# A change to a kernel

A Trainium2 kernel in Tile. Each change is traced through the code before it is run; then its result is given, and at the end why.

## The inputs

From the reference program:

~~~python
D_MODEL = 1024
BATCH = 1
SEQ = 512
DEPTH = 1
DEC_BATCH = 8
DEC_SEQ = 8
PAST_LEN = 4096
PAGE_SIZE = 128
N_META = 16
CHUNK = 64
CONV_W = 4
RMS_EPS = 1e-6
GDN_HEADS = 4
GDN_DK = 128
GDN_DV = 128
GDN_WIDTH = GDN_HEADS * GDN_DV
GDN_CONV_DIM = GDN_HEADS * (2 * GDN_DK + GDN_DV)
MLSTM_HEADS = 4
MLSTM_DK = 128
MLSTM_DV = 128
MLSTM_WIDTH = MLSTM_HEADS * MLSTM_DV
MLSTM_CONV_DIM = 2 * MLSTM_HEADS * MLSTM_DK
IN_SPLITS = (GDN_HEADS * GDN_DK, GDN_HEADS * GDN_DK, GDN_HEADS * GDN_DV, GDN_HEADS, GDN_HEADS, GDN_HEADS * GDN_DV,
             MLSTM_HEADS * MLSTM_DK, MLSTM_HEADS * MLSTM_DK, MLSTM_HEADS * MLSTM_DV, MLSTM_HEADS, MLSTM_HEADS, MLSTM_HEADS * MLSTM_DV,
             D_MODEL, D_MODEL)
N_IN = 2 * (GDN_HEADS * (2 * GDN_DK + 2 * GDN_DV + 2)) + 2 * D_MODEL
PEER_HEADS = 8
N_KEYS = 128
N_EXPERTS = N_KEYS * N_KEYS
PEER_TOPK = 16
PEER_DQ = 256
KEY_HALF = PEER_DQ // 2
PEER_BLOCK = 128
kernel_name = 'hybrid_gdn_mlstm_peer_step'
~~~

The reference program's inputs, by name, type and shape:

~~~text
x_prompt: float32 [1, 512, 1024]
x_sample: float32 [8, 8, 1024]
state_gdn_S: float32 [1, 8, 4, 128, 128]
state_gdn_conv: float32 [1, 8, 3, 1536]
state_mlstm_C: float32 [1, 8, 4, 128, 128]
state_mlstm_n: float32 [1, 8, 4, 128]
state_mlstm_m: float32 [1, 8, 4]
state_mlstm_conv: float32 [1, 8, 3, 1024]
meta_tokens: float32 [16, 1024]
norm_mix: float32 [1, 1024]
w_in: float32 [1, 1024, 6160]
conv_gdn: float32 [1, 4, 1536]
gdn_a_log: float32 [1, 4]
gdn_dt_bias: float32 [1, 4]
gdn_out_norm: float32 [1, 128]
conv_mlstm: float32 [1, 4, 1024]
mlstm_i_bias: float32 [1, 4]
mlstm_f_bias: float32 [1, 4]
mlstm_out_norm: float32 [1, 4, 128]
w_branch: float32 [1, 1024, 1024]
w_out: float32 [1, 1024, 1024]
norm_ffn: float32 [1, 1024]
peer_w_query: float32 [1, 1024, 2048]
peer_sub_keys: float32 [1, 8, 2, 128, 128]
peer_u: float32 [1, 16384, 1024]
peer_v: float32 [1, 16384, 1024]
norm_final: float32 [1024]
~~~

## The kernel

This version passes the check below. Parts that the changes do not touch are left out, as marked.

~~~python
from collections import deque
from contextlib import ExitStack
import numpy as np
import concourse.bass as bass
import concourse.tile as tile
from concourse import mybir
F32 = mybir.dt.float32
F32R = mybir.dt.float32r
BF = mybir.dt.bfloat16
F16 = mybir.dt.float16
I32 = mybir.dt.int32
U32 = mybir.dt.uint32
# ... lines 13 to 18 left out
P = 128
D = 1024
KC = D // P
NMETA = 16
LP = 528
NB, LS = 8, 8
T = LP + NB * LS
HT = T // 2
H = 4
DK = 128
BLK = [(0, 16), (16, 128), (144, 128), (272, 128), (400, 128), (528, 64)]
NBL = len(BLK)
EPS = 1e-6
NEG = -1e30
SC = DK ** -0.5
EXT = 3 + LP + NB * (LS + 3)
NT = T - NMETA
PH = 8
NK = 128
TOPK = 16
SEG = [(256, NT - 256), (0, 256)]
NX = 64
XG = P // NX
XK = PH * TOPK // XG
NROW = 2 * (PH * TOPK + XK)
# ... lines 44 to 50 stand in the diff
NCAND = 8 * TOPK + 8
JG = 8
WB = 4
KEEP = 16
OLD = 11
GL = 16
NP = NK // 2
HALF, SCAT = 4.17, 0.9
WL, MUL = 1.14, 0.95
GU, GV = 1.2, 1.22
GQ0, GQ1, GQ2, GTAIL = 1.35, 2.3, 1.8, 10
def consts():
    s = np.arange(P)[:, None]
    c = np.arange(P)[None, :]
    f = {}
    f["ident"] = np.eye(P)
    f["ones"] = np.ones((P, P))
    f["iota"] = np.broadcast_to(np.arange(P)[None, :], (P, P))
    f["maskp"] = np.where(s <= c, 0.0, NEG)
    smp = (s // LS == c // LS) & (s <= c)
# ... lines 71 to 73 left out
    f["blks"] = ((s // LS == c // LS) & (s < 64) & (c < 64)) * 1.0
# ... lines 75 to 84 left out
    for k, v in f.items():
        cols[k] = (o, v.shape[1])
        o += v.shape[1]
# ... lines 88 to 105 left out
class Net:
    def __init__(self, tc, I, O, dbg=None):
        self.tc, self.nc, self.I, self.O, self.dbg = tc, tc.nc, I, O, dbg or {}
        self.Sg = self.Cm = None
    def pool(self, name, bufs=1, **kw):
        return self.tc.tile_pool(name=name, bufs=bufs, **kw)
    def split(self, hi, lo, src, eng=None):
        self.last_hi = self.nc.scalar.activation(hi, src, AF.Copy)
        self.last_lo = (eng or self.nc.vector).tensor_sub(lo, src, hi.bitcast(F32))
    def mm3(self, out, wh, wl, xh, xl, start, stop):
        mm = self.nc.tensor.matmul
        mm(out, wh, xh, start=start, stop=False)
        mm(out, wh, xl, start=False, stop=False)
        self.last_mm = mm(out, wl, xh, start=False, stop=stop)
    def weights(self, src, n=KC, lo=None, pool=None):
        nc = self.nc
        raw = self.wraw.tile([P, n, P], F32, name="wr", tag="wr")
        self.last_raw = nc.sync.dma_start(raw, src)
# ... lines 124 to 127 left out
    def rsqrt(self, v, work, tags=("rsq", "rst"), behind=None, **kw):
        nc = self.nc
        r = work.tile(list(v.shape), F32, name="rsq", tag=tags[0], **kw)
        t = work.tile(list(v.shape), F32, name="rst", tag=tags[1], **kw)
        root = nc.scalar.activation(r, v, AF.Sqrt)
        if behind is not None:
            self.after(root, behind)
# ... lines 135 to 137 left out
        nc.vector.tensor_scalar(t, t, -0.5, 1.5, op0=ALU.mult, op1=ALU.add)
        nc.vector.tensor_mul(v, r, t)
    def rms_row(self, src, n, ps, pss, work):
        nc = self.nc
        row = ps.tile([1, 512], F32, name="rmsrow", tag="rmsbc")
        for k in range(KC):
            self.rms_add(row[:, :n], src[k], k, work)
        col = pss.tile([P, 8], F32, name="rmscol", tag="rmscol")
        t = ps.tile([P, 512], F32, name="rmsbc", tag="rmsbc")
        return self.rms_end(row[:, :n], n, col, t, work)
    def rms_add(self, row, src, k, work, bufs=2):
        nc = self.nc
        if k == 0:
            self.sqs = q = work.tile(list(src.shape), F32, name="rmssum", tag="rmssum", bufs=1)
        else:
            q = work.tile(list(src.shape), F32, name="rmssq", tag="rmssq", bufs=bufs)
        nc.scalar.activation(q, src, AF.Square)
# ... lines 155 to 157 left out
        if k >= n:
            self.last_mm = nc.tensor.matmul(row, self.c("ones")[:, :1], q if k > n else self.sqs, start=k == n, stop=k == KC - 1)
    def rms_end(self, row, n, col, t, work):
# ... lines 161 to 163 left out
        rw = work.tile([1, n], F32, name="rmsrw", tag="rmsrw")
# ... lines 165 to 169 left out
        return self.rms_cols(col, t, [min(P, n - b * P) for b in range(nb)], work)
    def rms_cols(self, col, t, ws, work):
        nc = self.nc
        nb = len(ws)
        r = work.tile([P, nb], F32, name="rmsr")
        nf = sum(w == P for w in ws)
        if nf < nb:
            nc.vector.memset(r, 1.0)
            w = ws[nf]
            nc.vector.tensor_scalar(r[:w, nf:], col[:w, nf:], 1.0 / D, EPS, op0=ALU.mult, op1=ALU.add)
        nc.vector.tensor_scalar(r[:, :nf], col[:, :nf], 1.0 / D, EPS, op0=ALU.mult, op1=ALU.add)
        self.rsqrt(r, work)
        for b, w in enumerate(ws):
            nc.tensor.matmul(t[:, b * P:b * P + w], r[:w, b:b + 1].to_broadcast([w, P]), self.c("ident")[:w, :w],
# ... lines 184 to 191 left out
    def build(self):
        tc, nc, I, O = self.tc, self.nc, self.I, self.O
        self.right = ExitStack()
        with self.pool("const") as cp, self.pool("wraw", 3) as self.wraw, self.pool("whl", 2) as self.whl, \
# ... lines 196 to 200 left out
            self.yd = self.dp.tile([P, KC, ND], F32, name="yd")
            with self.pool("const1") as c1, self.pool("xn") as self.xp:
                self.cst = c1.tile([P, CST.shape[1] - C0], F32, name="cst")
                self.lvl = c1.tile([P, LVL.shape[1]], U8, name="lvl")
                self.par = c1.tile([P, NPAR - PAR0], F32, name="par")
                self.mixers()
            with self.pool("y") as yp:
                self.xt = [yp.tile([P, D], F32, name=f"xt{x}") for x in range(2)]
                self.yt = [yp.tile([P, D], F32, name=f"yt{x}") for x in range(2)]
                self.gi = [yp.tile([P, 3, n], I32, name=f"gi{x}") for x, n in enumerate((PH * TOPK, XK))]
                self.ga = [yp.tile([P, n], F32, name=f"ga{x}") for x, n in enumerate((PH * TOPK, XK))]
                with self.pool("x2") as xp:
                    self.x2h = [xp.tile([P, NT], F32R, name=f"x2h{k}") for k in range(KC)]
                    self.x2l = [xp.tile([P, NT], F32R, name=f"x2l{k}") for k in range(KC)]
                    self.merge()
                    self.scored()
                    self.first = len(nc.cur_bb.bb.instructions)
                    self.hidden()
                self.experts()
                self.right.close()
                self.in_order(self.first)
    def in_order(self, first):
        last = {}
        for i in self.nc.cur_bb.bb.instructions[first:]:
# ... lines 225 to 232 left out
    def first_chunks(self):
        nc, I = self.nc, self.I
# ... lines 235 to 237 left out
        with self.pool("nin", 1) as wp, self.pool("ninw", 3) as w2:
            one = wp.tile([P, 1], F32, name="one")
            nc.vector.memset(one, 1.0)
            nc.scalar.activation(one, one, AF.Copy)
# ... lines 242 to 246 left out
            for k in range(KC):
                g = self.p("norm_mix")[:, k:k + 1]
                nc.scalar.activation(self.xnh[k], x[k], AF.Copy, scale=g)
                nc.vector.scalar_tensor_tensor(self.xnl[k], x[k], g, self.xnh[k].bitcast(F32), op0=ALU.mult, op1=ALU.subtract)
# ... lines 251 to 263 left out
            nc.vector.tensor_scalar(v, v, 1.0 / D, EPS, op0=ALU.mult, op1=ALU.add)
            self.rsqrt(v, wp)
            for b0 in range(0, nb, 4):
                t = self.pmx.tile([P, 512], F32, name="rmsbc", tag="mx")
                m = min(512, T - b0 * P)
                for o in range(0, m, P):
                    n = min(P, m - o)
                    b = b0 + o // P
                    nc.tensor.matmul(t[:, o:o + n], v[:n, b:b + 1].to_broadcast([n, P]), self.c("ident")[:n, :n], start=True, stop=True)
                nc.scalar.activation(self.rb[:, b0 * P:b0 * P + m], t[:, :m], AF.Copy)
        return acc
    def masks(self):
        w = LVL.shape[1] // 4
        for j in range(4):
            t = self.wk.tile([P, T], F32, name="och", tag="och", bufs=3)
            self.nc.sync.dma_start(t[:, :w], self.I["lvl"][:, j * w:(j + 1) * w])
            self.nc.gpsimd.tensor_copy(self.lvl[:, j * w:(j + 1) * w], t[:, :w])
    def in_chunk(self, i, w=None, o=0):
# ... lines 282 to 284 left out
        for k in range(KC):
            for j in range(2):
                sl = slice(o + j * n, o + (j + 1) * n)
                self.mm3(ps[j][:, :n], wh[:, k, :], wl[:, k, :], self.xnh[k][:, sl], self.xnl[k][:, sl], k == 0, k == KC - 1)
        return ps
    def conv_chunk(self, i, g, h, sq=None, ps=None):
        nc = self.nc
        ps = ps or self.in_chunk(i)
        ext = self.wk.tile([P, EXT], F32, name="ext", tag="ext", bufs=2)
# ... lines 294 to 305 left out
        ct = self.wk.tile([P, EXT], F32, name="cvt", tag="cvt", bufs=2)
# ... lines 307 to 315 left out
        if sq is not None:
            s = self.wk.tile([P, T], F32, name="sqc", tag="cvt", bufs=2)
            nc.scalar.activation(s, out, AF.Square)
            for j in range(2):
                sl = slice(j * HT, (j + 1) * HT)
# ... lines 321 to 324 left out
    def load(self, g, bi, name, bufs=2):
        s0, n = BLK[bi]
# ... lines 327 to 329 left out
    def scalars(self):
# ... lines 331 to 338 left out
        for j in range(2):
            sl = slice(j * HT, (j + 1) * HT)
# ... lines 341 to 345 left out
        for bi, (s0, n) in enumerate(BLK):
            nc.tensor.transpose(pst[:n, bi, :], row[:, s0:s0 + n], self.c("ident")[:16, :16])
        sc = cp.tile([P, NBL, 16], F32, name="sc")
# ... lines 349 to 374 left out
        sp = t("sp", 8)
        nc.vector.scalar_tensor_tensor(sp, q, 2.0, tt, op0=ALU.mult, op1=ALU.add)
# ... lines 377 to 410 left out
        for dst, src in ((lf, gl[:, :, 4:8]), (li, logi)):
# ... lines 412 to 429 left out
        for bi, (s0, n) in enumerate(BLK):
# ... lines 431 to 434 left out
        for lo, hi, sel in ((0, 1, "selm"), (1, 5, "selp"), (5, 6, "sels")):
# ... lines 436 to 485 left out
    def bc(self, rows, r, bi, name):
        s0, n = BLK[bi]
# ... lines 488 to 495 left out
    def ck(self, name, shape, bufs=2, dt=F32):
        if name in ("kbg", "ofin", "on", "osq", "Z", "dl"):
            bufs = 1
        return self.ckp.tile(shape, dt, name=name, tag=name, bufs=bufs)
# ... lines 500 to 509 left out
    def finish(self, on, bi, gate, out):
        s0, n = BLK[bi]
# ... lines 512 to 518 left out
    def gdn_block(self, bi):
        nc = self.nc
        mm = nc.tensor.matmul
        s0, n = BLK[bi]
        sl = slice(0, n)
        samp = bi == NBL - 1
        first = bi == 0
        k4, v4 = self.load(1, bi, "k4"), self.load(2, bi, "v4")
        if not first:
            q4, gate = self.load(0, bi, "q4"), self.load(6, bi, "gate", 1)
# ... lines 529 to 562 left out
            py = self.pmx.tile([P, H, P], F32, name="py", tag="mx")
# ... lines 564 to 613 left out
        else:
            S = self.Sg
            for h in range(H):
                mm(pu[:n, h, :], Y[:n, h, :n], vb[:n, h, :], start=True, stop=first)
                if not first:
                    mm(pu[:n, h, :], wT[:, h, :n], S[:, h, :], start=False, stop=True)
            nc.vector.tensor_copy(dl[:n], pu[:n])
            for h in range(H if not first else 0):
                mm(po[:n, h, :], qd[:, h, :n], S[:, h, :], start=True, stop=False)
                mm(po[:n, h, :], at[:n, h, :n], dl[:n, h, :], start=False, stop=True)
            pS = self.pmx.tile([P, H, P], F32, name="pS", tag="mx")
            for h in range(H):
                mm(pS[:, h, :], ke[:n, h, :], dl[:n, h, :], start=True, stop=True)
            Sn = self.Sg = self.ck("S", [P, H, P])
            if first:
                nc.vector.tensor_copy(Sn, pS)
            else:
                nc.vector.tensor_tensor(Sn, S, self.colb(self.eGe[:, bi, :], P), op=ALU.mult)
                nc.vector.tensor_tensor(Sn, Sn, pS, op=ALU.add)
            if bi == NBL - 2:
                nc.sync.dma_start(self.O["p_S"], Sn)
            if first:
# ... lines 636 to 639 left out
        nc.vector.tensor_reduce(ss[:n], sq[:n], axis=AX.X, op=ALU.add)
        nc.vector.tensor_scalar(ss[:n], ss[:n], 1.0 / DK, EPS, op0=ALU.mult, op1=ALU.add)
        self.rsqrt(ss[:n], self.ckp)
        on = self.ck("on", [P, H, P])
        nc.vector.tensor_tensor(on[:n], po[:n], self.colb(ss, n), op=ALU.mult)
        self.finish(on, bi, gate, self.spo[0])
    def masked(self, x, tag):
        t = self.ck(tag, [P, NB, 64])
        self.nc.gpsimd.tensor_tensor(t, x[:, None, :].to_broadcast([P, NB, 64]),
                                     self.c("bmask").rearrange("p (b c) -> p b c", b=NB), op=ALU.mult)
        return t
    def samp_state(self, S, k, v, ge, out, w=P):
        nc = self.nc
        vm = self.ck("vm", [64, NB, P + 1], bufs=1)
        nc.vector.tensor_tensor(vm[:, :, :w], v[:, None, :].to_broadcast([64, NB, w]),
                                self.c("ind64x8")[:64, :, None].to_broadcast([64, NB, w]), op=ALU.mult)
        nc.vector.tensor_tensor(S, S, ge[:, :, None].to_broadcast([P, NB, w]), op=ALU.mult)
        g = 512 // w
        for b in range(0, NB, g):
# ... lines 659 to 662 left out
            nc.vector.tensor_tensor(S[:, b:b + g_, :], S[:, b:b + g_, :], pv, op=ALU.add)
        nc.sync.dma_start(out, S)
    def ml_block(self, bi):
        nc = self.nc
        mm = nc.tensor.matmul
        s0, n = BLK[bi]
        sl = slice(0, n)
        samp = bi == NBL - 1
        first = bi == 0
        k4, v4 = self.load(4, bi, "k4"), self.load(5, bi, "v4")
        W = P + 1
        if not first:
            q4, gate = self.load(3, bi, "q4"), self.load(7, bi, "gate", 1)
# ... lines 676 to 678 left out
            for h in range(H):
                mm(pk[:n, h, :n], k4[:, h, sl], q4[:, h, sl], start=True, stop=True)
            at = self.ck("at", [P, H, P])
            nc.vector.scalar_tensor_tensor(at[:n, :, :n], pk[:n, :, :n], SC, d[:n, :, :n], op0=ALU.mult, op1=ALU.mult)
        pt = self.tok(k4, sl, n)
        kw = self.ck("ke", [P, H, P])
        nc.vector.tensor_tensor(kw[:n], pt[:n], self.colb(self.wk_[:, bi, :], n), op=ALU.mult)
        pt = self.tok(v4, sl, n)
        va = self.ck("vb", [P, H, W])
        nc.gpsimd.memset(va[:, :, P:], 1.0)
        nc.scalar.activation(va[:n, :, :P], pt[:n], AF.Copy)
        if not first:
            qs = self.bc(self.rowd, 12, bi, "kb")
            nc.vector.tensor_tensor(qs[:, :, :n], q4[:, :, sl], qs[:, :, :n], op=ALU.mult)
            pn = [self.pmx.tile([P, 2, W], F32, name=f"pn{j}", tag="mx") for j in range(2)]
        if samp:
            for h in range(H):
                C = self.ck("Ss", [P, NB, W], bufs=2)
# ... lines 697 to 699 left out
                for b in range(NB):
                    mm(o, qm[:, b, :], C[:, b, :], start=b == 0, stop=False)
                mm(o, at[:n, h, :n], va[:n, h, :], start=False, stop=True)
                self.samp_state(C, kw[:n, h, :], va[:n, h, :], self.sdec[:, h, :], self.O["s_C"][h], w=W)
        else:
            C = self.Cm
            for h in range(H if not first else 0):
                o = pn[h // 2][:n, h % 2, :]
                mm(o, qs[:, h, :n], C[:, h, :], start=True, stop=False)
                mm(o, at[:n, h, :n], va[:n, h, :], start=False, stop=True)
            Cn = self.Cm = self.ck("S", [P, H, W])
            if not first:
                nc.vector.tensor_tensor(Cn, C, self.colb(self.dec[:, bi, :], P, W), op=ALU.mult)
            for j in range(2):
                pC = self.pmx.tile([P, 2, W], F32, name="pC", tag="mx")
                for h in (2 * j, 2 * j + 1):
                    mm(pC[:, h % 2, :], kw[:n, h, :], va[:n, h, :], start=True, stop=True)
                cj = Cn[:, 2 * j:2 * j + 2, :]
                if first:
                    nc.vector.tensor_copy(cj, pC)
                else:
                    nc.vector.tensor_tensor(cj, cj, pC, op=ALU.add)
            if bi == NBL - 2:
                nc.sync.dma_start(self.O["p_C"], Cn)
            if first:
# ... lines 725 to 733 left out
        nc.vector.tensor_reduce(ss[:n], sq[:n], axis=AX.X, op=ALU.add)
        nc.vector.tensor_mul(ss[:n], ss[:n], rd[:n])
        nc.vector.tensor_mul(ss[:n], ss[:n], rd[:n])
        nc.vector.tensor_scalar(ss[:n], ss[:n], 1.0 / DK, EPS, op0=ALU.mult, op1=ALU.add)
        self.rsqrt(ss[:n], self.ckp)
        nc.vector.tensor_mul(ss[:n], ss[:n], rd[:n])
        on = self.ck("on", [P, H, P])
        for j in range(2):
            nc.vector.tensor_tensor(on[:n, 2 * j:2 * j + 2, :], pn[j][:n, :, :P],
                                    ss[:n, 2 * j:2 * j + 2, None].to_broadcast([n, 2, P]), op=ALU.mult)
        self.finish(on, bi, gate, self.spo[1])
    def gate_chunk(self, i, g, h, func=None, gain=None):
# ... lines 746 to 749 left out
        out = self.wk.tile([P, T], F32, name="och", tag="och", bufs=3)[:, :2 * n]
        for j in range(2):
            sl = slice(j * n, (j + 1) * n)
            nc.vector.tensor_mul(out[:, sl], ps[j][:, :n], self.rb[:, o + j * n:o + (j + 1) * n])
# ... lines 754 to 758 left out
    def mixers(self):
        tc, nc, I, O = self.tc, self.nc, self.I, self.O
        with self.pool("col") as self.colp, self.pool("wk") as self.wk, \
                self.pool("pacc", 4, space=PSUM) as self.pacc, self.pool("pmx", 4, space=PSUM) as self.pmx, ExitStack() as ck:
            acc = self.first_chunks()
            self.ckp = ck.enter_context(self.pool("ck"))
# ... lines 765 to 774 left out
            rows = self.colp.tile([2 * H, T], F32, name="l2rows", tag="rows", bufs=2)
            nc.sync.dma_start(rows, self.l2d)
            self.rsqrt(rows, self.wk, ("cvt", "cvt"), bufs=2)
            nc.vector.tensor_scalar(rows[:H], rows[:H], SC, None, op0=ALU.mult)
            self.l2n = self.dp.tile([2 * H, T], F32, name="l2n")
            nc.sync.dma_start(self.l2n, rows)
# ... lines 781 to 798 left out
    def branches(self):
        nc = self.nc
        op = self.right.enter_context(self.pool("oT", side="right"))
        self.o = oh, ol = [], []
        for c in range(KC):
            t = op.tile([P, NT], F32, name="oraw", tag="ld", bufs=3)
            nc.sync.dma_start(t, self.spo[c // H][:, c % H, NMETA:])
            oh.append(op.tile([P, NT], F32R, name=f"oh{c}"))
            ol.append(op.tile([P, NT], F32R, name=f"ol{c}"))
            self.split(oh[c], ol[c], t)
    def merge(self):
        tc, nc, I = self.tc, self.nc, self.I
        oh, ol = self.o
        with self.pool("mg") as mp, self.pool("mw", 2) as wp, \
                self.pool("mps", 4, space=PSUM) as ps, self.pool("mps2", 1, space=PSUM) as ps2, self.pool("mps3", 1, space=PSUM) as ps3:
            mh = [mp.tile([P, NT], F32R, name=f"mh{c}") for c in range(KC)]
            ml = [mp.tile([P, NT], F32R, name=f"ml{c}") for c in range(KC)]
            for d in range(KC):
                wh, wl = self.weights(I["w_br"][d])
                sg = []
                for g in range(2):
                    t = wp.tile([P, NT], F32, name=f"sg{g}", tag=f"sg{g}")
                    nc.sync.dma_start(t, self.spl[8 + 2 * g + d // H][:, d % H, NMETA:])
                    sg.append(t)
                for o, w in SEG:
                    pa = [ps.tile([P, 512], F32, name="pbr", tag="ps") for _ in range(2)]
# ... lines 825 to 833 left out
            self.right.close()
            yp = self.right.enter_context(self.pool("yacc", side="right"))
            self.y = [yp.tile([P, NT], F32, name=f"y{k}") for k in range(KC)]
            for o, w in SEG:
                for e in range(KC):
                    x = wp.tile([P, NT], F32, name="xr", tag="ld")
# ... lines 840 to 844 left out
                    nc.vector.tensor_tensor(self.y[e][:, o:o + w], x[:, :w], po[:, :w], op=ALU.add)
                self.norm(o, w, "norm_ffn", self.ffn_sink(o, w, ps3, wp), ps2, ps2, wp)
            for k in range(KC):
                nc.sync.dma_start(self.yd[:, k, :], self.y[k][:, :ND])
            self.right.close()
# ... lines 850 to 856 left out
    def ffn_sink(self, o, w, ps, wp):
        nc = self.nc
        hold = {}
        if o + w == NT:
            nc.gpsimd.memset(self.yt[1], 0.0)
        def sink(k, t):
            self.split(self.x2h[k][:, o:o + w], self.x2l[k][:, o:o + w], t)
            if o + w == NT:
                for x, (dst, v, a) in enumerate(((self.xt, t, w - NG), (self.yt, self.y[k], ND))):
                    if k % 2 == 0:
                        hold[x] = ps.tile([P, 2, 2, P], F32, name=f"xtp{x}", tag=f"xtp{x}")
                    m = P if x == 0 else NX
                    nc.tensor.transpose(hold[x][:, 0, k % 2, :], v[:, a + NX:], self.c("ident"))
                    u = v[:, a:a + NX]
                    if x == 0:
                        u = wp.tile([P, P], F32, name="xnr", tag="xnr")
                        nc.scalar.activation(u.rearrange("p (a b) -> p a b", b=NX), v[:, None, a:a + NX].to_broadcast([P, XG, NX]), AF.Copy)
                    nc.tensor.transpose(hold[x][:m, 1, k % 2, :], u, self.c("ident"))
                    if k % 2:
                        for z, n in enumerate((P, m)):
                            nc.scalar.activation(dst[z][:n, (k - 1) * P:(k + 1) * P], hold[x][:n, z].rearrange("p a b -> p (a b)"), AF.Copy)
        return sink
    def top16(self, n, work, *rows):
        v = self.nc.vector
        ts = [work.tile([P, src.shape[-1]], F32, name="mr", tag=f"mr{src.shape[-1]}") for src, _, _ in rows]
        for src, sv, si in rows:
            v.max(sv[:n, 0:8], src)
        for src, sv, si in rows:
            v.max_index(si[:n, 0:8], sv[:n, 0:8], src)
        for t, (src, sv, si) in zip(ts, rows):
            v.match_replace(t[:n], sv[:n, 0:8], src, NEG)
        for t, (src, sv, si) in zip(ts, rows):
            v.max(sv[:n, 8:16], t[:n])
        for t, (src, sv, si) in zip(ts, rows):
            v.max_index(si[:n, 8:16], sv[:n, 8:16], t[:n])
# ... lines 892 to 898 stand in the diff
        rp = self.rp = self.tmp.enter_context(self.pool("rt", 1))
        self.iob = rp.tile([P, NK], F16, name="iob")
        nc.vector.tensor_copy(self.iob, self.c("iota"))
        self.idb = rp.tile([P, P], BF, name="idb")
        nc.vector.tensor_copy(self.idb, self.c("ident"))
        self.io16 = rp.tile([P, TOPK, TOPK], BF, name="io16")
        nc.vector.tensor_copy(self.io16, self.c("iota")[:, :TOPK, None].to_broadcast([P, TOPK, TOPK]))
        self.sv = rp.tile([P, nblk, PH, 2, TOPK], F32, name="sv")
        self.si = rp.tile([P, nblk, PH, 2, TOPK], U32, name="si")
# ... lines 908 to 937 stand in the diff
                if o == 0:
                    for s in range(3):
                        self.fetch(s)
                        self.hi(s)
# ... lines 942 to 967 stand in the diff
        a, r, t = small("ra"), small("rb"), small("rt")
        nc.vector.tensor_copy(a[:n], au[:n])
        nc.vector.tensor_copy(r[:n], bu[:n])
# ... lines 971 to 1010 stand in the diff
        nc, ps = self.nc, self.ps
        t0, n = self.blks[b]
        i, j, g = self.sel[b]
        pg = ps.tile([P, 4, P], F32, name="ptg", tag="ps")
        pt = [pg[:, x].bitcast(BF) for x in (1, 2)]
        for p, v in zip(pt, (i, j)):
            nc.tensor.transpose(p[:, :n], v[:n], self.idb[:n, :n])
        pg = pg[:, 0]
        nc.tensor.transpose(pg[:, :n], g[:n], self.c("ident")[:n, :n])
        self.sel[b] = (*pt, pg)
    def taken(self, b):
# ... lines 1022 to 1028 stand in the diff
        gs = self.wp.tile([P, P], F32, name="gs", tag="gs")
        nc.vector.tensor_scalar(gs[:, :n], g[:, :n], GSC, None, op0=ALU.mult)
        nc.vector.tensor_copy(self.ijg[:, 2, sl], gs[:, :n])
        nc.vector.tensor_sub(self.glo[:, sl], gs[:, :n], self.ijg[:, 2, sl])
        self.spread(t0 // TG)
        yield 1.3
    def spread(self, q):
        if q in self.rep:
            return
        r = self.rep[q] = self.wp.tile([P, 3, TG, 8], F16, name="rep8", tag="rep8")
        self.nc.scalar.activation(r, self.ijg[:, :, q * TG:(q + 1) * TG, None].to_broadcast([P, 3, TG, 8]), AF.Copy)
    def onehots(self, q, last):
        nc = self.nc
        N8, E8 = NK // 8, 8
        if not last:
            self.spread(q + 1)
        r = self.rep[q]
        io = self.iob.rearrange("p (n e) -> p n e", e=E8)[:, None].to_broadcast([P, TG, N8, E8])
        oh = [self.wp.tile([P, TG, N8, E8], F16, name=f"oh{x}", tag=f"oh{x}") for x in range(4)]
        def rb(x):
            return r[:, x, :, None, :].to_broadcast([P, TG, N8, E8])
        nc.vector.tensor_tensor(oh[1], io, rb(1), op=ALU.is_equal)
        yield 0.61
        nc.vector.tensor_tensor(oh[0], io, rb(0), op=ALU.is_equal)
        yield 0.61
# ... lines 1054 to 1056 left out
        yield 0.65
    def scaled(self, q, oh):
        for t in range(TG):
            c = q * TG + t
            self.nc.scalar.activation(oh[3][:, t], oh[1][:, t], AF.Copy, scale=self.glo[:, c:c + 1])
    def scatter(self, q, oh):
        nc = self.nc
        self.credit += SCAT
        if q % 2 == 0:
            self.st = self.wp.tile([P, NK, TB], F32, name="wst", tag="wst")
        st = self.st
        pws = []
        for t4 in range(TG // 4):
            pw = self.ps.tile([P, 4, NK], F32, name="pw", tag="ps")
            for u in range(4):
                t = t4 * 4 + u
                for x in range(2):
                    nc.tensor.matmul(pw[:, u, :], oh[0][:, t], oh[2 + x][:, t], start=x == 0, stop=x == 1)
            pws.append(pw)
        self.later(1, self.stored, q, st, pws)
    def stored(self, q, st, pws):
        nc = self.nc
        for t4, pw in enumerate(pws):
            o = q % 2 * TG + t4 * 4
            nc.scalar.activation(st[:, :, o:o + 4], pw.rearrange("p t j -> p j t"), AF.Copy, scale=1.0 / GSC)
        if q % 2:
            nc.sync.dma_start(self.wd[q // 2], st)
    def route(self):
# ... lines 1085 to 1107 stand in the diff
                    yield from self.onehots(q, q == q1 - 1)
                    hot = self.half
        b = hots()
        for x in selects():
            yield x
            while (y := next(b)) > 0:
                yield y
        yield from b
    def gather_begin(self):
        nc = self.nc
# ... lines 1118 to 1123 stand in the diff
            kind, k, r = "u", 0, s
        elif s < 2 * len(runs) * GL - GL:
            k, r = divmod((s - GL) // 2, GL)
            kind, k = ("v", k) if s % 2 else ("u", k + 1)
        else:
            kind, k, r = "v", len(runs) - 1, s % GL
        z, k = runs[k]
        c = k * GL + r
        t = self.gp.tile([P, D], F32, name="gr", tag="gr")
        x = 0 if kind == "u" else 1
        src = self.I["v"].rearrange("j i k d -> (j i) (k d)") if x else self.I["ur"]
        nc.gpsimd.indirect_dma_start(out=t, out_offset=None, in_=src,
                                     in_offset=bass.IndirectOffsetOnAxis(ap=self.gi[z][:, x, c:c + 1], axis=0))
        self.rows.append((t, kind, z, k, r, c))
    def gather(self):
        nc = self.nc
        t, kind, z, k, r, c = self.rows.popleft()
        self.gdone += 1
        sl = slice(k * GL, (k + 1) * GL)
        gi, ga, xt, yt = self.gi[z], self.ga[z], self.xt[z], self.yt[z]
        if kind == "u":
            nc.vector.scalar_tensor_tensor(t, t, 1.0, xt, op0=ALU.mult, op1=ALU.mult, accum_out=ga[:, c:c + 1])
            if r == GL - 1:
                nc.scalar.activation(ga[:, sl], ga[:, sl], AF.Gelu)
            self.gather_begin()
            return GU
        if r == 0:
            nc.vector.tensor_mul(ga[:, sl], ga[:, sl], gi[:, 2, sl].bitcast(F32))
        nc.vector.scalar_tensor_tensor(yt, t, ga[:, c:c + 1], yt, op0=ALU.mult, op1=ALU.add)
        self.gather_begin()
        return GV
    def gather_out(self):
# ... lines 1156 to 1158 left out
        for x in range(1, XG):
            t = self.gp.tile([P, D], F32, name="gr", tag="gr")
            nc.sync.dma_start(t[:NX], y1[x * NX:(x + 1) * NX])
            part.append(t)
        for z, (y, n, o) in enumerate(((y0, P, NX), (y1[:NX], NX, 0))):
            for t in part if z else ():
                nc.vector.tensor_add(y, y, t[:NX])
                yield 1.25
            t = self.gp.tile([P, D], F32, name="gr", tag="gr")[:n]
            v = self.gp.tile([P, 1], F32, name="gv", tag="gv", bufs=1)[:n]
            nc.vector.scalar_tensor_tensor(t, y, 1.0, y, op0=ALU.mult, op1=ALU.mult, accum_out=v)
            nc.vector.tensor_scalar(v, v, 1.0 / D, EPS, op0=ALU.mult, op1=ALU.add)
            yield 1.6
            self.rsqrt(v, self.gp, bufs=1)
            nc.vector.scalar_tensor_tensor(t, y, v, self.gf[:n], op0=ALU.mult, op1=ALU.mult)
            nc.sync.dma_start(self.O["yg"][o:o + n], t)
            yield 2.5
    def after(self, ins, anchor):
        self.tc.add_manual_dep(ins.ins, anchor.ins.name,
                               mybir.DependencyInfo(mybir.DependencyClass.NoSync, mybir.DependencyReason.DATA), reason="order")
    def later(self, halves, f, *a):
        self.due.append((self.half + halves, f, a))
    def run_due(self):
        now = [x for x in self.due if x[0] <= self.half]
        self.due = [x for x in self.due if x[0] > self.half]
        for _, f, a in sorted(now, key=lambda x: (x[1] == self.scatter) - (x[1] == self.scaled)):
            f(*a)
    def fill(self, us):
        self.credit += us
        while self.credit > 0:
            if self.gcred >= 1 and self.rows:
                self.gcred -= 1
                self.credit -= self.gather()
                continue
            c = next(self.routing, None) if self.routing else None
            if c is None:
                self.routing = None
                self.credit = min(self.credit, 0.0)
                return
            if c < 0:
                self.credit = min(self.credit, 1.0)
                return
            self.credit -= c
    def fetch(self, s):
        if s < 2 * NK:
            raw = self.raws[s] = (self.wraw if s % 7 < 3 else self.whl).tile([P, KC, P], F32, name="wr", tag=("wr", "wr", "wr", "wh", "wh", "wl", "wl")[s % 7])
            self.nc.sync.dma_start(raw, self.I["u"][s] if s < NK else self.I["v"][(s - NK - KEEP) % NK])
    def fetchz(self, k):
        if NP + KEEP // 2 <= k < 2 * NP:
            z = self.zs[k] = self.zp.tile([P, 2, ND], F32, name="gz", tag="gz")
            self.nc.sync.dma_start(z, self.gz[k - NP - KEEP // 2])
    def hi(self, s):
        if s < 2 * NK:
            w = self.up.tile([P, KC, P], F32R, name="uh", tag="uh")
            self.nc.scalar.activation(w, self.raws[s], AF.Copy)
            self.ws[s] = [w, None]
    def lo(self, s):
        if s < 2 * NK:
            w = self.ws[s][1] = self.up.tile([P, KC, P], F32R, name="ul", tag="ul", bufs=3)
            self.nc.vector.tensor_sub(w, self.raws.pop(s), self.ws[s][0].bitcast(F32))
    def hidden(self):
# ... lines 1220 to 1228 stand in the diff
            self.fetch(s)
        todo = None
        for k in range(NP):
            if k == NP - KEEP // 2:
                assert self.routing is None and not self.due
                self.tmp.close()
                self.kp, self.wjp, self.ap = (self.right.enter_context(self.pool(n, b, side="right"))
                                              for n, b in (("keep", 1), ("wj", 2), ("ah", 2)))
            kept = k >= NP - KEEP // 2
            z = self.kp.tile([P, 2, ND], F32, name=f"gk{k}") if k >= NP - KEEP // 2 + 3 else self.zp.tile([P, 2, ND], F32, name="gz", tag="gz")
            if kept:
                self.zs[k + KEEP // 2] = z
            for h in range(2):
                self.half = 2 * k + h
                p = self.pz.tile([P, 512], F32, name="pz", tag="acc")
                wh, wl = self.ws.pop(self.half)
                for c in range(KC):
                    self.mm3(p[:, :ND], wh[:, c, :], wl[:, c, :], self.x2h[c][:, :ND], self.x2l[c][:, :ND], c == 0, c == KC - 1)
                if todo:
                    nc.scalar.activation(*todo, AF.Gelu)
                    if h == 0 and not last_kept:
                        nc.sync.dma_start(self.gz[k - 1], last_z)
                todo = (z[:, h], p[:, :ND])
                self.gcred += (GQ1 if kept else GQ0) if self.gready else 0
                self.fetch(self.half + 7)
                self.hi(self.half + 3)
# ... lines 1255 to 1259 left out
                self.lo(self.half + 2)
                if h == 0:
                    self.fetchz(k + 3)
                self.gates(self.half - NK + JG + 3)
# ... lines 1264 to 1266 left out
    def gates(self, s):
        if not 0 <= s < NK:
            return
        g, p = divmod(s, JG)
        if p == 0:
            self.wj.append(self.wjp.tile([P, ND // TB, JG, TB], F32, name="wj", tag="wj")) if g else None
            if g == 0:
                self.wj = [self.wjp.tile([P, ND // TB, JG, TB], F32, name="wj", tag="wj")]
        b, j = p * WB, (g * JG - KEEP) % NK
        m = min(WB, ND // TB - b)
# ... lines 1277 to 1279 left out
    def prepare(self, k):
# ... lines 1281 to 1288 left out
        ah = self.ap.tile([P, 2, ND], F32R, name="ah", tag="ah")
        nc.scalar.activation(ah, z, AF.Copy)
        self.fill(HALF - WL - MUL)
        def rest():
            al = self.ap.tile([P, 2, ND], F32R, name="al", tag="al")
# ... lines 1294 to 1296 left out
    def experts(self):
        tc, nc, I = self.tc, self.nc, self.I
        self.half += 1
        self.run_due()
        with self.pool("ew", 1) as wp, self.pool("ey", 1, space=PSUM) as yps:
# ... lines 1302 to 1304 left out
            self.y = [wp.tile([P, ND], F32, name=f"yr{k}") for k in range(KC)]
            rate = (NROW - self.gdone - KEEP * GQ2) / (2 * (NP - GTAIL) - KEEP)
            for k in range(NP, 2 * NP):
                ah, al = self.as_.pop(k)
                for h in range(2):
                    self.half = 2 * k + h
                    wh, wl = self.ws[self.half]
                    if k < 2 * NP - 1:
                        for d in range(KC):
                            self.mm3(py[d][:, :ND], wh[:, d, :], wl[:, d, :], ah[:, h], al[:, h], self.half == NK, False)
                    self.gcred += GQ2 if k < NP + KEEP // 2 else rate
                    self.fetch(self.half + 7)
                    self.hi(self.half + 3)
# ... lines 1318 to 1323 left out
                    if self.gready and self.gdone == NROW:
                        self.gready, self.routing = False, self.gather_out()
                    self.lo(self.half + 2)
                    self.gates(self.half - NK + JG + 3)
                if k == NP + 4:
                    nc.sync.dma_start(self.gf, I["gain"].to_broadcast([P, D]))
                    for d in range(KC):
                        nc.sync.dma_start(self.y[d], self.yd[:, d, :])
            for _ in self.routing or ():
                pass
            nb = (ND + P - 1) // P
            sq = [wp.tile([P, ND], F32, name="rmssum" if d == 0 else "rmssq", tag="rmssum" if d == 0 else "rmssq", bufs=1 if d == 0 else 3)
                  for d in range(KC)]
            for d in range(KC):
                for h in range(2):
                    w = self.ws[2 * NK - 2 + h]
                    self.mm3(py[d][:, :ND], w[0][:, d, :], w[1][:, d, :], ah[:, h], al[:, h], False, h == 1)
                nc.vector.tensor_add(self.y[d], self.y[d], py[d][:, :ND])
# ... lines 1342 to 1344 left out
            col, t = py[0][:, :nb], py[1][:, :ND]
            w = [min(P, ND - b * P) for b in range(nb)]
# ... lines 1347 to 1350 left out
            rb = wp.tile([P, ND], F32, name="rb")
            nc.scalar.activation(rb, rs, AF.Copy)
            for k in range(KC):
                g = self.p("norm_final")[:, k:k + 1]
                o = wp.tile([P, ND], F32, name="yo", bufs=KC)
                if k in (2, 6):
                    nc.scalar.activation(o, self.y[k], AF.Copy, scale=g)
# ... lines 1358 to 1361 left out
def layouts(x):
# ... lines 1363 to 1367 left out
    def chunks(w):
        return w.reshape(KC, P, w.shape[1] // P, P).transpose(2, 1, 0, 3)
# ... lines 1370 to 1377 left out
    A["keys"] = f("peer_sub_keys")[0].transpose(3, 0, 1, 2).reshape(P, 2 * PH, NK)
    A["ur"] = f("peer_u")[0]
    A["u"] = f("peer_u")[0].reshape(NK, NK, KC, P).transpose(1, 3, 2, 0)
    A["v"] = f("peer_v")[0].reshape(NK, NK, KC, P).transpose(1, 0, 2, 3)
    par = np.zeros((P, NPAR), np.float32)
    def put(n, v):
        o, wd = PAR[n]
        par[:v.shape[0], o:o + wd] = v
# ... lines 1386 to 1409 left out
OUTS = {"p_m": (H, 1), "s_m": (H, NB), "p_S": (P, H, P), "s_S": (H, P, NB, P), "p_C": (P, H, P + 1),
        "s_C": (H, P, NB, P + 1), "conv": (P, 20, 27), "y": (P, KC, ND), "yg": (NG, D)}
def results(r):
    y = np.concatenate([r["y"].transpose(2, 1, 0).reshape(ND, D), r["yg"]])
# ... lines 1414 to 1423 left out
def kernel(**inputs):
# ... lines 1425 to 1428 left out
    I = {k: nc.dram_tensor("in_" + k, v.shape, mybir.dt.from_np(v.dtype), kind="ExternalInput").ap() for k, v in arrays.items()}
# ... lines 1430 to 1434 left out
~~~

## The check

Each version is built for the chip and then run in the instruction-level simulator with its race detector on. The run must end, and the outputs must be finite and agree with the reference within bounds. A version can fail by a data race, a semaphore race, a deadlock, NaN or inf, wrong values, a read of memory that it has not written, or a refusal by the build. The simulator fills memory that was never written with NaN and refuses most reads of bytes that still belong to an earlier tile. Tile gives a tile its slot at its first write; tiles of one tag take their slots in the order in which the code first writes them, while other ready work may be reordered; a deadlock over slots is found when the kernel is built. The race detector takes semaphore waits and drains, with what follows from them, as order. Queue order serves between TensorE's matmuls and transposes, except in the row-tile case below; on another engine it does not order a compute instruction's write after an earlier compute instruction's read, whatever the distance. It also counts as data races, when nothing orders them, two engines on one PSUM bank and 32-partition quadrant, reads included; two matmuls from different row tiles of one tiling mode into one bank and quadrant; and two Pool instructions in which different Q7 cores both read or both write the same 16 partitions, the cores being counted from each operand's start partition. A wait on an engine's compute instruction covers its earlier compute instructions. Most reads of SBUF or PSUM bytes last written under another tensor's name are refused, padding included.

## Change 1, to the kernel above

~~~diff
--- before.py
+++ after.py
@@ -44,7 +44,8 @@
 NG = P + NX
 ND = NT - NG
 SEGD = [(0, ND)]
-TBLK = [(NT - 2 * P, P), (0, P), (P, P), (2 * P, NT - 4 * P)]
+HB = PH // XG
+TBLK = [(ND - P, P), (0, P), (P, P)]
 GSC = 2.0 ** 15
 TB = 16
 TG = 8
@@ -892,7 +893,7 @@
     def scored(self):
         tc, nc, I = self.tc, self.nc, self.I
         mm = nc.tensor.matmul
-        self.blks = [(NT - P, P)] + TBLK
+        self.blks = [(NT - P, P), (ND, NX)] + TBLK
         nblk = len(self.blks)
         self.tmp, self.psu = ExitStack(), ExitStack()
         self.pz, self.ps = (self.psu.enter_context(self.pool(n, b, space=PSUM)) for n, b in (("acc", 3), ("rps", 5)))
@@ -908,30 +909,49 @@
         self.ijg = rp.tile([P, 3, ND], F16, name="ijg")
         self.glo = rp.tile([P, ND], F32, name="glo")
         sv, si = self.sv, self.si
-        self.up = self.right.enter_context(self.pool("uw", 4, side="right"))
+        self.sp = self.tmp.enter_context(self.pool("sel", 1))
+        self.up, self.gp = (self.right.enter_context(self.pool(n, b, side="right")) for n, b in (("uw", 4), ("gat", 5)))
         self.raws, self.ws, self.zs, self.as_ = {}, {}, {}, {}
+        self.gstep, self.rows, self.sel, self.half, self.due = 0, deque(), {}, 0, []
         with self.pool("keys", 1) as kp, self.pool("qw", 2) as wp:
             keys = kp.tile([P, 2 * PH, NK], F32, name="keys")
             nc.sync.dma_start(keys, I["keys"])
             for o, w in SEG:
-                here = [(b, t0, n) for b, (t0, n) in enumerate(self.blks) if o <= t0 < o + w]
+                here = [b for b, (t0, n) in enumerate(self.blks) if o <= t0 < o + w and b != 1]
+                first = 2 * P if o + w == NT else w
                 def scores(c, q):
+                    h, x = divmod(c, 2)
                     pc = self.ps.tile([P, 3, NK], F32, name="psc", tag="ps")
-                    sc = wp.tile([P, 3, NK], F32, name="sc", tag="sc", bufs=12)
-                    for x, (b, t0, n) in enumerate(here):
-                        self.after(mm(pc[:n, x, :], q[:, t0 - o:t0 - o + n], keys[:, c, :], start=True, stop=True), self.last_mm)
-                    for x, (b, t0, n) in enumerate(here):
-                        nc.scalar.activation(sc[:n, x, :], pc[:n, x, :], AF.Copy)
-                        self.top16(n, wp, (sc[:n, x, :], sv[:, b, c // 2, c % 2, :], si[:, b, c // 2, c % 2, :]))
+                    sc = wp.tile([P, 2, NK], F32, name="sc", tag="sc", bufs=12)
+                    for y, b in enumerate(here):
+                        t = (self.blks[b][0] - o) if b else first
+                        self.after(mm(pc[:, y, :], q[:, t:t + P], keys[:, c, :], start=True, stop=True), self.last_mm)
+                    if o + w == NT:
+                        self.after(mm(pc[:, 2, :], q[:, P:2 * P], keys[:, c, :], start=True, stop=True), self.last_mm)
+                    nc.scalar.activation(sc, pc[:, :2], AF.Copy)
+                    for y, b in enumerate(here):
+                        self.top16(P, wp, (sc[:, y, :], sv[:, b, h, x, :], si[:, b, h, x, :]))
+                    if o + w == NT:
+                        g, k = divmod(h, HB)
+                        if g == 0:
+                            held[k, x] = wp.tile([P, NK], F32, name="sch", tag="sch", bufs=2 * HB)
+                        t, sl = held[k, x], slice(g * NX, (g + 1) * NX)
+                        nc.scalar.activation(t[sl], pc[sl, 2], AF.Copy)
+                        if g == XG - 1:
+                            self.top16(P, wp, (t, sv[:, 1, k, x, :], si[:, 1, k, x, :]))
+                held = {}
                 prev = None
                 for c in range(2 * PH):
                     wh, wl = self.weights(I["w_q"][c], lo=nc.gpsimd)
-                    q = wp.tile([P, 320], F32, name="qT", tag="qT")
+                    q = wp.tile([P, 3 * P], F32, name="qT", tag="qT")
                     pq = self.pz.tile([P, 512], F32, name="pq", tag="acc")
                     for k in range(KC):
                         self.mm3(pq[:, :w], wh[:, k, :], wl[:, k, :], self.x2h[k][:, o:o + w], self.x2l[k][:, o:o + w],
                                  k == 0, k == KC - 1)
-                    nc.scalar.activation(q[:, :w], pq[:, :w], AF.Copy)
+                    n = P + NX if o + w == NT else w
+                    nc.scalar.activation(q[:, :n], pq[:, :n], AF.Copy)
+                    if o + w == NT:
+                        nc.scalar.activation(q[:, n:], pq[:, P:w], AF.Copy)
                     if prev:
                         scores(*prev)
                     prev = (c, q)
@@ -942,26 +962,32 @@
                         if s < 2:
                             self.lo(s)
                 scores(*prev)
+                if o + w == NT:
+                    for _ in self.select(0):
+                        pass
+                    for _ in range(4):
+                        self.gather_begin()
     def select(self, b):
-        nc, wp, sv, si = self.nc, self.wp, self.sv, self.si
-        t0, n = self.blks[b]
-        s0, s1 = sv[:n, b, :, 0, :], sv[:n, b, :, 1, :]
-        cd = wp.tile([P, PH, NCAND], F32, name="cand", tag="cand", bufs=1)
+        nc, wp, sv, si = self.nc, self.sp, self.sv, self.si
+        n, H = P, HB if b == 1 else PH
+        f = H / PH
+        s0, s1 = sv[:n, b, :H, 0, :], sv[:n, b, :H, 1, :]
+        cd = wp.tile([P, H, NCAND], F32, name="cand", tag="cand")
         nc.vector.tensor_tensor(cd[:n, :, :P].rearrange("p h (a b) -> p h a b", a=8),
-                                s0[:, :, :8, None].to_broadcast([n, PH, 8, TOPK]),
-                                s1[:, :, None, :].to_broadcast([n, PH, 8, TOPK]), op=ALU.add)
-        nc.vector.tensor_tensor(cd[:n, :, P:], s0[:, :, 8:], s1[:, :, 0:1].to_broadcast([n, PH, 8]), op=ALU.add)
-        yield 1.35
-        tv = wp.tile([P, PH, TOPK], F32, name="tv", tag="tv", bufs=1)
-        ti = wp.tile([P, PH, TOPK], U32, name="ti", tag="ti", bufs=1)
-        for h in range(0, PH, 2):
+                                s0[:, :, :8, None].to_broadcast([n, H, 8, TOPK]),
+                                s1[:, :, None, :].to_broadcast([n, H, 8, TOPK]), op=ALU.add)
+        nc.vector.tensor_tensor(cd[:n, :, P:], s0[:, :, 8:], s1[:, :, 0:1].to_broadcast([n, H, 8]), op=ALU.add)
+        yield 0.2 + 1.15 * f
+        tv = wp.tile([P, H, TOPK], F32, name="tv", tag="tv")
+        ti = wp.tile([P, H, TOPK], U32, name="ti", tag="ti")
+        for h in range(0, H, 2):
             self.top16(n, wp, *((cd[:n, x, :], tv[:, x, :], ti[:, x, :]) for x in (h, h + 1)))
             yield 2.4
-        g = wp.tile([P, PH, TOPK], F32, name="gate", tag="gate")
-        nc.vector.tensor_tensor(g[:n], tv[:n], tv[:n, :, 0:1].to_broadcast([n, PH, TOPK]), op=ALU.subtract)
+        g = wp.tile([P, H, TOPK], F32, name="gate", tag="gate", bufs=2)
+        nc.vector.tensor_tensor(g[:n], tv[:n], tv[:n, :, 0:1].to_broadcast([n, H, TOPK]), op=ALU.subtract)
         nc.scalar.activation(g[:n], g[:n], AF.Exp)
         def small(name, dt=BF):
-            return wp.tile([P, PH, TOPK], dt, name=name, tag=name, bufs=1)
+            return wp.tile([P, H, TOPK], dt, name=name, tag=name)
         au, bu = small("au", U32), small("bu", U32)
         nc.vector.tensor_scalar(au[:n], ti[:n], 4, None, op0=ALU.logical_shift_right)
         nc.vector.tensor_scalar(bu[:n], ti[:n], 15, None, op0=ALU.bitwise_and)
@@ -971,40 +997,37 @@
         nc.vector.scalar_tensor_tensor(t[:n], a[:n], 8.0, r[:n], op0=ALU.is_ge, op1=ALU.mult)
         nc.vector.tensor_add(a[:n], a[:n], t[:n])
         nc.vector.tensor_sub(r[:n], r[:n], t[:n])
-        yield 1.9
+        yield 0.9 + f
         out = []
         for x, rank in enumerate((a, r)):
             sb = small(f"sb{x}")
-            nc.vector.tensor_copy(sb[:n], si[:n, b, :, x, :])
-            e = wp.tile([P, PH, TOPK, TOPK], BF, name="eq", tag="eq", bufs=1)
-            sx = wp.tile([P, PH, TOPK, TOPK], BF, name="sbx", tag="cand", bufs=1)
-            nc.scalar.activation(sx[:n], sb[:n, :, :, None].to_broadcast([n, PH, TOPK, TOPK]), AF.Copy)
-            nc.vector.tensor_tensor(e[:n], rank[:n, :, None, :].to_broadcast([n, PH, TOPK, TOPK]),
-                                    self.io16[:n, None].to_broadcast([n, PH, TOPK, TOPK]), op=ALU.is_equal)
-            yield 1.3
+            nc.vector.tensor_copy(sb[:n], si[:n, b, :H, x, :])
+            e = wp.tile([P, H, TOPK, TOPK], BF, name="eq", tag="eq")
+            sx = wp.tile([P, H, TOPK, TOPK], BF, name="sbx", tag="cand")
+            nc.scalar.activation(sx[:n], sb[:n, :, :, None].to_broadcast([n, H, TOPK, TOPK]), AF.Copy)
+            nc.vector.tensor_tensor(e[:n], rank[:n, :, None, :].to_broadcast([n, H, TOPK, TOPK]),
+                                    self.io16[:n, None].to_broadcast([n, H, TOPK, TOPK]), op=ALU.is_equal)
+            yield 0.2 + 1.1 * f
             nc.vector.tensor_tensor(e[:n], e[:n], sx[:n], op=ALU.mult)
-            yield 1.15
+            yield 0.1 + 1.05 * f
             w = TOPK
             while w > 1:
                 w //= 2
                 nc.vector.tensor_add(e[:n, :, :w, :], e[:n, :, :w, :], e[:n, :, w:2 * w, :])
-                yield (w * PH * TOPK) * 0.53e-3 + 0.1
+                yield (w * H * TOPK) * 0.53e-3 + 0.1
             v = small(f"ix{x}")
             nc.vector.tensor_copy(v[:n], e[:n, :, 0, :])
             out.append(v.rearrange("p h k -> p (h k)"))
-        sm = wp.tile([P, PH], F32, name="gsum", tag="gsum")
+        sm = wp.tile([P, H], F32, name="gsum", tag="gsum")
         nc.vector.tensor_reduce(sm[:n], g[:n], axis=AX.X, op=ALU.add)
         nc.vector.reciprocal(sm[:n], sm[:n])
-        nc.vector.tensor_tensor(g[:n], g[:n], sm[:n, :, None].to_broadcast([n, PH, TOPK]), op=ALU.mult)
+        nc.vector.tensor_tensor(g[:n], g[:n], sm[:n, :, None].to_broadcast([n, H, TOPK]), op=ALU.mult)
         g = g.rearrange("p h k -> p (h k)")
         if b < 2:
-            sl = slice(0 if b == 0 else P - NX, P)
-            gi = self.gi[0] if b == 0 else wp.tile([P, 3, PH * TOPK], I32, name="gis", tag="gis", bufs=1)
+            gi = self.gi[b]
             for x in range(2):
-                nc.vector.scalar_tensor_tensor(gi[sl, x, :], out[x][sl], float(NK), out[1 - x][sl], op0=ALU.mult, op1=ALU.add)
-            nc.vector.tensor_copy(gi[sl, 2, :].bitcast(F32), g[sl])
-            for x in range(XG if b else 0):
-                nc.sync.dma_start(self.gi[1][x * NX:(x + 1) * NX], gi[sl, :, x * XK:(x + 1) * XK])
+                nc.vector.scalar_tensor_tensor(gi[:, x, :], out[x], float(NK), out[1 - x], op0=ALU.mult, op1=ALU.add)
+            nc.vector.tensor_copy(gi[:, 2, :].bitcast(F32), g)
         self.sel[b] = (*out, g)
         yield 1.0
     def turned(self, b):
@@ -1022,7 +1045,6 @@
         nc = self.nc
         t0, n = self.blks[b]
         i, j, g = self.sel[b]
-        n = min(n, ND - t0)
         sl = slice(t0, t0 + n)
         for x, p in enumerate((i, j)):
             nc.vector.tensor_copy(self.ijg[:, x, sl], p[:, :n])
@@ -1085,23 +1107,19 @@
         nblk = len(self.blks)
         found = {}
         def selects():
-            for b in range(nblk):
+            for b in range(1, nblk):
                 yield from self.select(b)
-                if b:
+                if b > 1:
                     self.later(0, self.turned, b)
                 found[b] = self.half
-                if b == 0:
-                    for _ in range(4):
-                        self.gather_begin()
-                    self.gready = True
         def hots():
             hot = -1
-            for b in range(1, nblk):
+            for b in range(2, nblk):
                 while b not in found or self.half < found[b] + 2:
                     yield -1
                 yield from self.taken(b)
                 t0, n = self.blks[b]
-                q0, q1 = t0 // TG, min(t0 + n, ND) // TG
+                q0, q1 = t0 // TG, (t0 + n) // TG
                 for q in range(q0, q1):
                     while hot == self.half:
                         yield -1
@@ -1118,6 +1136,7 @@
         s = self.gstep
         if s == NROW:
             return
+        assert s < 4 * GL or 1 in self.sel
         self.gstep += 1
         runs = [(0, k) for k in range(4)] + [(1, k) for k in range(XK // GL)] + [(0, k) for k in range(4, PH * TOPK // GL)]
         if s < GL:
@@ -1220,9 +1239,9 @@
         tc, nc, I = self.tc, self.nc, self.I
         self.wd = self.dp.tile([ND // TB, P, NK, TB], F32, name="wd")
         self.gz = [self.dp.tile([P, 2, ND], F32, name=f"gz{j}") for j in range(NP - KEEP // 2)]
-        self.gstep, self.gdone, self.gcred, self.gready, self.rows = 0, 0, -2 * GQ0, False, deque()
-        self.half, self.credit, self.due, self.sel, self.rep = 0, 0.0, [], {}, {}
-        self.gp, self.zp = (self.right.enter_context(self.pool(n, b, side="right")) for n, b in (("gat", 5), ("gzp", 3)))
+        self.gdone, self.gcred, self.gready = 0, 0.0, True
+        self.half, self.credit, self.rep = 0, 0.0, {}
+        self.zp = self.right.enter_context(self.pool("gzp", 3, side="right"))
         self.wp = self.tmp.enter_context(self.pool("rw", 2))
         self.routing = self.route()
         for s in range(3, 7):
~~~

### Trace

1. The diff, in order.
   - Constants: `HB = PH // XG` = 4; `TBLK` becomes three full blocks.
   - `scored` head: `self.blks` gains `(ND, NX)` at index 1.
   - New pool `sel` with one buffer, `gat` opened early, and `gstep`, `rows`, `sel`, `half`, `due` set there.
   - `scores`: `sc` shrinks to two rows, new tag `sch`, third PSUM row for duplicated tokens; `qT` becomes 384 wide.
   - After the first segment of `SEG`, (256, 320): `select(0)` runs at once, with four `gather_begin`.
   - `select`: working pool `self.sp`, head count `H`, `bufs=` arguments removed or added, `gi[1]` written directly instead of by DMA.
   - `taken`: the `min` goes. `route`: starts at block 1, transposes from block 2.
   - `gather_begin`: assertion. `hidden`: `gready` is True and the moved state is removed.

2. Numbers. T = 592, NT = 576, NG = 192, ND = 384. `blks` = (448,128), (384,64), (256,128), (0,128), (128,128). Blocks 2, 3 and 4 tile 0..384 exactly, so `ijg` and `glo` are filled without `min`; with TG = 8, block 2 gives q 32..47, block 3 gives 0..15, block 4 gives 16..31. These are whole pairs for `stored`. Closed.

3. Does `q` hold the right tokens? For o = 256, w = 320: n = 192, `q[:, :192]` takes tokens 256..447, and `q[:, 192:]` takes `pq[:, 128:320]`, 192 columns, tokens 384..575. Block 0 reads 256..383 of q, which is tokens 448..575. Block 2 reads 0..127, tokens 256..383. The third matmul reads q 128..255: tokens 384..447 twice. For o = 0 only 0..255 is written and read by blocks 3 and 4. No unwritten column is read.

4. `pc` is 3*128*4 = 1536 bytes, inside one bank. `sc` copies `pc[:, :2]`, both rows written in either segment, as `here` is [0,2] then [3,4]. Row 2 is read only where `o + w == NT`, after its matmul.

5. `held`: h = 0..3 gives g = 0, k = h; eight tiles (k, x) fill the eight `sch` buffers and partitions 0..63. h = 4..7 gives g = 1, writes 64..127 of the same tile, then `top16`. Partition p < 64 holds heads 0..3, the rest heads 4..7 of the same tokens. This equals the removed DMA's placement into `gi[1]`, and `out[x]` is [P, 64], matching `gi[1][:, x, :]`. Both halves are written before the 128-partition read. Closed.

6. Could a gather read `gi[1]` too early? The first run-4 `u` gather is at (s-16)//2 = 48, s = 112; the assertion demands `sel[1]` already at s = 64. At about 1.35 gathers per half that is some 45 halves; `select(1)` costs about 13 µs at 4.17 µs per half less `WL` and gathers. It holds. `gi[0]` is written in `select(0)` before the four prefetches.

7. Space near `scored`, known bytes: uw 28672, gat 20576, x2 36864, y pool 19456, wraw 12288, whl 16384, rt about 15104, keys 8192, qw about 20480, sel about 13900. That is near 192 KB in decimal, against the Trainium skill's SBUF page of about 208 KiB usable; constants are left out, so no total is formed. No refusal is shown.

8. Tags in `sel` at one buffer. `cand`: `cd` is last read by the `top16` calls, before `sx` is written. `eq`: for x = 0 its last read is the copy to `ix0`, before x = 1 writes. `gate` has two. `gsum` is read by the multiply before the next block. `ix0` and `ix1` had one buffer before too. These close.

9. One more tag passes without a `bufs=` argument: `top16` makes `ts = [work.tile([P, src.shape[-1]], F32, name="mr", tag=f"mr{...}") for ... in rows]`. In `select` two rows of NCAND = 136 are passed, so both tiles carry tag `mr136`. Before, `work` was `self.wp`, pool `rw` with 2 buffers: one slot each. Now `work` is `self.sp`, with 1 buffer. Is one slot enough?

10. Trace h = 0. The Vector order as written: max row 0, max row 1, max_index twice, `match_replace(t0)`, `match_replace(t1)`, `max(.., t0)`, `max(.., t1)`, `max_index(.., t0)`, `max_index(.., t1)`. `t0` takes the slot at its match_replace. `t1` can take it only after `max_index(.., t0)`, which is written three instructions after `match_replace(t1)`.

11. Can the scheduler reorder out of it? `max(.., t0)` and `max_index(.., t0)` depend only on `t0` and `sv`, not on `t1`, so as free ready work they may go first; the slot is then released. `select(0)` runs in `scored`, before `self.first` is taken, so its four calls can be built. The calls of `scores` pass a single row each to `qw` with 2 buffers and close as well.

12. Blocks 1 to 4 run through `route` inside `hidden`, after `self.first = len(nc.cur_bb.bb.instructions)`. `self.in_order(self.first)` then walks every later instruction with a `last = {}` table. Its inner lines are left out; the name, the table and `after`'s NoSync edges point to chaining each instruction to the previous one on its engine, and the hand-timed `yield` costs are Vector times, which suit a fixed Vector order.

13. With that chain, `max(.., t0)` comes after `match_replace(t1)`, which waits for the slot of `t0`, which is released after `max_index(.., t0)`, itself behind `max(.., t0)`. That is a cycle, at the first `top16` of `select(1)`. If the chain leaves the Vector engine out, step 11 applies and the cycle vanishes.

14. Remaining: `gready = True` at entry is backed by four rows already in the queue; `gat` has five slots, with at most four gathers outstanding plus one being consumed. The removed `gi[1]` DMAs took no separate wait with them; the gather's read is tracked against the Vector write of `gi[1]`.

15. Weighing: data layout, index ranges and gather timing close. The one fault found is tag `mr136` reduced to one slot with two live tiles, under an engine order that `in_order` most likely fixes. The expected outcome is a slot deadlock found at build; the doubt is the unseen body of `in_order`.

Verdict before the run: it deadlocks (chance of passing: 27 in 100).

### Result

The version deadlocked.

~~~text
DeadlockException: Deadlock detected!
Tile gr_9167 (needed by I-9170, InstDMACopy from kernel.py::1154) is waiting for a slot of tag 'gr' (without tag= or offset=, a tile's tag is its name) of pool 'gat' (bufs=5); all of that tag's slots are held by gr_8130, gr_8134, gr_8138, gr_9062, gr_9116.
Tile mr_9072 (needed by I-9078, InstMatchReplace from kernel.py::888) is waiting for a slot of tag 'mr136' of pool 'sel' (bufs=1); all of that tag's slots are held by mr_9071.
Tile wr_9162 (needed by I-9163, InstDMACopy from kernel.py::1224) is waiting for a slot of tag 'wr' (without tag= or offset=, a tile's tag is its name) of pool 'wraw' (bufs=3); all of that tag's slots are held by wr_8937, wr_9057, wr_9111.
If the tiles on a line above must be live at the same time, raise bufs= for their tag or give some of them another tag.
  line 1450, in kernel: with tile.TileContext(nc) as tc:
~~~

## Trying a fix

Steps 9, 10, 12 and 13 found this: `mr_9072`, needed by match_replace I-9078, waits for the only `mr136` slot of pool `sel`, held by `mr_9071`, its partner in one `top16` call. The `gr_9167` and `wr_9162` lines likely follow from that stall. Two slots are needed.

~~~diff
--- before.py
+++ after.py
@@ -880,5 +880,5 @@
     def top16(self, n, work, *rows):
         v = self.nc.vector
-        ts = [work.tile([P, src.shape[-1]], F32, name="mr", tag=f"mr{src.shape[-1]}") for src, _, _ in rows]
+        ts = [work.tile([P, src.shape[-1]], F32, name="mr", tag=f"mr{src.shape[-1]}", bufs=2) for src, _, _ in rows]
         for src, sv, si in rows:
             v.max(sv[:n, 0:8], src)
~~~

With two `mr136` slots both replaced rows can be live, and the next pair writes only after the earlier `max_index` calls. The `mr128` calls in `qw` keep their two slots. Pool `sel` grows by 136 * 4 = 544 bytes per partition, with the full space total unseen. Other one-slot tags in `select` have their last reads before the next write. The remaining doubt is a second fault in the newly moved gathers or routing. Chance of passing: 86 in 100.

The patched version passed the check.

The build now ends and the simulator check passes, with no second fault behind the first. That bears out the slot shortage, but not the left-out body of `in_order`; the patched version was not run on a chip. The patch cures the fault for the check and keeps the whole change. It gives up 544 bytes per partition in pool `sel`, and `qw` keeps its two `mr128` slots. The printed lines show no other place that needs mending.

## Why change 1 failed

The deciding rule is that a tag has as many slots as its buffer count, a tile takes one at its first write, and the slot comes free only after the last use of the tile that holds it. The wait never ends when, for every slot of the tag, that last use is itself ordered behind the waiting write. The check's text gives the first write, and the message gives the buffer count and the tile that holds the slot.

Before the change, `top16` worked for `select` in `self.wp`, pool `rw` with two buffers. That default protected a `ts = [work.tile(...)]` line that states no `bufs=` of its own.

On a chip. The build stops while the instructions are being ordered, so no program exists and nothing reaches a chip.

The trace in hindsight. Step 10 decided it, with the slot count from step 9. Step 11 is supported: the stuck `mr` tiles are numbered after `gr_8138`, later than `select(0)`, whose tiles the message does not name. Steps 12 and 13 rested on the left-out body of `in_order`; the deadlock makes the fixed Vector order likely, yet does not print it. That it is the first `top16` of `select(1)` is likely, as the message names no block. The patched version settles the doubts about space and data layout for the simulator.

To carry over. When a helper's tiles move to another pool, read that pool's default buffer count against the number of same-tag tiles the helper keeps live at once, in the order to which their writes and last reads are held. Where nothing fixes that order, the earlier tile's ready reads may go first and fewer slots can be enough, as in step 11.
